# A change to a kernel

A Trainium2 kernel in raw Bass. Each change is traced through the code before it is run; then its result is given, and at the end why.

## The inputs

From the reference program:

~~~python
D_MODEL = 1024
BATCH = 1
SEQ = 2048
DEPTH = 1
DEC_BATCH = 8
DEC_SEQ = 8
PAST_LEN = 16384
PAGE_SIZE = 128
MIX_WIDTH = D_MODEL
CONV_DIM = MIX_WIDTH // 2
CONV_GROUPS = 8
CONV_W = 3
HGRN_DIM = MIX_WIDTH - CONV_DIM
HGRN_HEAD_DIM = 128
HGRN_HEADS = HGRN_DIM // HGRN_HEAD_DIM
HGRN_CHUNK = 64
IN_PROJ_DIM = 3 * CONV_DIM + 4 * HGRN_DIM
N_GROUPS = 4
EXPERTS_PER_GROUP = 8
N_EXPERTS = N_GROUPS * EXPERTS_PER_GROUP
TOP_K = 2
D_EXPERT = D_MODEL // 4
MOE_BLOCK = 128
LN_EPS = 1e-5
RMS_EPS = 1e-6
DEEPNORM_ALPHA = (2 * DEPTH) ** 0.25
DEEPNORM_BETA = (8 * DEPTH) ** -0.25
kernel_name = "hymba_conv_hgrn2_hmoe_deepnorm_step"
_drawn_inputs = setup_inputs
def setup_inputs(seed: int = 0) -> dict:
    key = jax.random.key(seed)
    ks = jax.random.split(key, 20)
    f32 = jnp.float32
    nrm = lambda k, shape, s: jax.random.normal(k, shape, f32) * s
    return {
        "x_prompt": nrm(ks[0], (BATCH, SEQ, D_MODEL), 1.0),
        "x_sample": nrm(ks[1], (DEC_BATCH, DEC_SEQ, D_MODEL), 1.0),
        "state_conv": nrm(ks[2], (DEPTH, DEC_BATCH, CONV_W - 1, CONV_DIM), 1.0),
        "state_hgrn": nrm(ks[3], (DEPTH, DEC_BATCH, HGRN_HEADS, HGRN_HEAD_DIM, HGRN_HEAD_DIM), 0.5),
        "c_prompt": nrm(ks[4], (BATCH, D_MODEL), 1.0),
        "c_sample": nrm(ks[5], (DEC_BATCH, D_MODEL), 1.0),
        "hgrn_lb_logits": nrm(ks[6], (DEPTH, HGRN_DIM), 0.5),
        "w_mod": nrm(ks[7], (DEPTH, D_MODEL, 6 * D_MODEL), 0.5 * D_MODEL ** -0.5),
        "b_mod": nrm(ks[8], (DEPTH, 6 * D_MODEL), 0.02),
        "w_in": nrm(ks[9], (DEPTH, D_MODEL, IN_PROJ_DIM), D_MODEL ** -0.5),
        "conv_w": nrm(ks[10], (DEPTH, CONV_W, CONV_DIM), CONV_W ** -0.5),
        "gnorm_w": 1.0 + nrm(ks[11], (DEPTH, HGRN_HEAD_DIM), 0.02),
        "w_out": nrm(ks[12], (DEPTH, MIX_WIDTH, D_MODEL), DEEPNORM_BETA * MIX_WIDTH ** -0.5),
        "ln_g": 1.0 + nrm(ks[13], (DEPTH, 2, D_MODEL), 0.02),
        "ln_b": nrm(ks[14], (DEPTH, 2, D_MODEL), 0.02),
        "w_router_group": nrm(ks[15], (DEPTH, D_MODEL, N_GROUPS), D_MODEL ** -0.5),
        "w_router_expert": nrm(ks[16], (DEPTH, D_MODEL, N_EXPERTS), D_MODEL ** -0.5),
        "w_e_gate": nrm(ks[17], (DEPTH, N_EXPERTS, D_MODEL, D_EXPERT), D_MODEL ** -0.5),
        "w_e_up": nrm(ks[18], (DEPTH, N_EXPERTS, D_MODEL, D_EXPERT), D_MODEL ** -0.5),
        "w_e_down": nrm(ks[19], (DEPTH, N_EXPERTS, D_EXPERT, D_MODEL), DEEPNORM_BETA * D_EXPERT ** -0.5),
    }
def setup_inputs(seed=0):
    import zlib
    import numpy as np
    out = dict(_drawn_inputs(seed))
    spreads = {}
    factors = {'state_hgrn': 6.848, 'gnorm_w': 112.337, 'state_conv': 4.267}
    for name, (base, spread) in spreads.items():
        noise = np.random.default_rng([zlib.crc32(name.encode()), seed]).standard_normal(out[name].shape)
        drawn = base * np.exp(spread * noise) if base else spread * noise
        out[name] = __import__('jax').numpy.asarray(drawn.astype(out[name].dtype))
    for name, factor in factors.items():
        out[name] = (out[name] * factor).astype(out[name].dtype)
    return out
~~~

## The kernel

This version passes the check below. Parts that the changes do not touch are left out, as marked.

~~~python
from contextlib import ExitStack
import numpy as np
import concourse.bass as bass
from concourse import mybir
P = 128
D = 1024
KT = D // P
SEQ = 2048
DEC_B = 8
DEC_L = 8
NSAMP = DEC_B * DEC_L
NTOK = SEQ + NSAMP
# ... lines 13 to 30 left out
TILES = SEQ // P + 1
CAP = (TILES) * P
RAW = 3
LN_EPS = 1e-5
RMS_EPS = 1e-6
ALPHA = 2.0 ** 0.25
# ... lines 37 to 52 left out
def wait_apart(eng, sem, value, tick):
    eng.wait_ge(sem, value)
    eng.sem_inc(tick, 1)
def row_bcast(row, parts):
    return row.partition_broadcast(parts)
def modulation_phase(nc, io, keep, scr):
# ... lines 59 to 62 left out
    with ExitStack() as ctx:
        sb = lambda name, shape, dt=F32: ctx.enter_context(nc.sbuf_tensor(name, shape, dt))
        ps = lambda name, shape: ctx.enter_context(nc.psum_tensor(name, shape, F32))
        sem = lambda name: ctx.enter_context(nc.semaphore(name))
# ... lines 67 to 91 left out
        with nc.Block() as block:
            @block.sync
            def _(sp):
                sp.dma_start(c_rows[0:1, :], io["c_prompt"]).then_inc(c_in, 16)
                sp.dma_start(c_rows[1:NROW, :], io["c_sample"]).then_inc(c_in, 16)
                for s in range(2):
                    sp.dma_start(w_ring[:, s], wv[:, :, bass.ds(s * 512, 512)]).then_inc(w_in[s], 16)
                with sp.Fori(1, NCHUNK // 2) as i:
                    for s in range(2):
                        sp.wait_ge(prod, 2 * i + s - 1)
                        sp.dma_start(w_ring[:, s], wv[:, :, bass.ds(i * 1024 + s * 512, 512)]).then_inc(w_in[s], 16)
                sp.wait_ge(evac, NCHUNK + 2)
                sp.dma_start(scr["mod"], mod[:, :]).then_inc(mod_out, 16)
# ... lines 105 to 182 left out
            def _(dve):
                dve.sem_inc(evac, 2)
# ... lines 185 to 191 left out
                dve.tensor_tensor(lbt[:, 1, :], lbt[:, 0, :], lbt[:, 0, :], ALU.subtract).then_inc(lb_d, 1)
# ... lines 193 to 220 left out
                with dve.Fori(0, NCHUNK // 2) as i:
                    for s in range(2):
                        dve.wait_ge(prod, 2 * i + s + 1)
                        dve.tensor_tensor(mod[:, bass.ds(i * 1024 + s * 512, 512)], ps_m[s][0:NROW, :],
                                          b_rows[:, bass.ds(i * 1024 + s * 512, 512)], ALU.add).then_inc(evac, 1)
# ... lines 226 to 229 left out
def mixer_phase(nc, io, keep, scr, outs):
# ... lines 231 to 233 left out
    with ExitStack() as ctx:
        sb = lambda name, shape, dt=F32: ctx.enter_context(nc.sbuf_tensor(name, shape, dt))
        ps = lambda name, shape: ctx.enter_context(nc.psum_tensor(name, shape, F32))
        sem = lambda name: ctx.enter_context(nc.semaphore(name))
# ... lines 238 to 283 left out
        tick = sem("tick")
        x_in = sem("x_in")
# ... lines 286 to 324 left out
        with nc.Block() as block:
            @block.sync
            def _(sp):
                def load_tile(u, h, j):
                    wait_apart(sp, lo_done, NT * u + (lag[j] + RC), tick)
                    sp.dma_start(w_raw[:, j % WS], wv[:, :, bass.ds(h * P + UNIT_COLS[j], P)]).then_inc(raw_in[j % WS], 16)
# ... lines 331 to 350 left out
            def _(act):
# ... lines 352 to 364 left out
                act.sem_inc(u_rdy, 2)
# ... lines 366 to 421 left out
            def _(pool):
                def load_x(seg):
                    pool.dma_start(x_rows[:, :, :], io["x_prompt"][0, bass.ds(seg * SP_TOK, SP_TOK), :]
                                 .rearrange("(t p) d -> p t d", p=P)).then_inc(x_in, 16)
                    pool.dma_start(xs_rows[:, :], io["x_sample"].rearrange("b l d -> (b l) d")[bass.ds(seg * SS_TOK, SS_TOK), :]).then_inc(x_in, 16)
                pool.sem_inc(yc_rdy, 1)
                pool.sem_inc(s1_rdy, 1)
                pool.sem_inc(yr_rdy, 1)
                pool.sem_inc(stored, 1)
                ss_off = SEQ
                load_x(0)
                def segment(seg):
                    with pool.Fori(0, HEADS) as h:
# ... lines 435 to 446 left out
                        pool.tensor_tensor(o_r[:, :], o_ms[:, :], keep["neg_half"][:, 0:NCH + 1], ALU.pow).then_inc(o_rs, 1)
# ... lines 448 to 463 left out
                        pool.sem_inc(stored, 1)
# ... lines 465 to 470 left out
            def _(pe):
                for s in range(2):
                    pe.sem_inc(pr_free[s], 1)
                    pe.sem_inc(pa_free[s], 1)
                pe.sem_inc(pt_free, 1)
                pe.sem_inc(po_free, 1)
                pe.sem_inc(proj_done, RC)
                with pe.Fori(0, SEGS) as seg:
                    pe.wait_ge(x_in, 32 * seg + 32)
# ... lines 480 to 604 left out
            def _(dve):
                def split_lo(u, j):
                    dve.wait_ge(hi_done, NT * u + (j + 1))
                    dve.tensor_tensor(w_lo[:, j % WS], w_raw[:, j % WS], w_hi[:, j % WS].bitcast(F32), ALU.subtract).then_inc(lo_done, 1)
# ... lines 609 to 623 left out
                dve.sem_inc(lo_done, RC)
                dve.sem_inc(gates, 1)
# ... lines 626 to 630 left out
                with dve.Fori(0, SEGS) as seg:
                    for k in range(KT):
# ... lines 633 to 636 left out
                        dve.tensor_tensor(u_lo[:, k, :], u_f[:, k % 2, :], u_hi[:, k, :].bitcast(F32), ALU.subtract).then_inc(u_rdy, 1)
                    with dve.Fori(0, HEADS) as h:
# ... lines 639 to 643 left out
                        dve.tensor_scalar(wl0[:, :], f_sig[:, :], par[:, 1:2], par[:, 0:1], ALU.mult, ALU.add).then_inc(pr_free[0], 1)
# ... lines 645 to 671 left out
                        dve.sem_inc(pt_free, 1)
                        dve.wait_ge(ev, 6 * u + 4)
                        dve.sem_inc(pr_free[0], 1)
# ... lines 675 to 695 left out
                        dve.sem_inc(pt_free, 1)
                        split_next(u, 5)
                        dve.wait_ge(ev, 6 * u + 5)
                        dve.sem_inc(pr_free[0], 1)
# ... lines 700 to 703 left out
                        dve.sem_inc(a_rdy, 1)
# ... lines 705 to 713 left out
                        dve.sem_inc(pa_free[1], 1)
# ... lines 715 to 723 left out
                        dve.sem_inc(s_rdy, 1)
                        dve.tensor_copy(state[:, bass.ds(h, 1), :].rearrange("p a v -> p (a v)"), s_chain[:, NCH, :]).then_inc(pt_free, 1)
# ... lines 726 to 737 left out
                        dve.sem_inc(pa_free[0], 1)
                        dve.sem_inc(po_free, 1)
                        dve.tensor_reduce(o_ss[:, :], o_sq[:, :, :], axis=AX.X, op=ALU.add)
                        dve.drain()
                        dve.tensor_scalar(o_ms[:, :], o_ss[:, :], 1.0 / P, RMS_EPS, ALU.mult, ALU.add).then_inc(o_mean, 1)
# ... lines 743 to 746 left out
                        dve.sem_inc(pr_free[1], 1)
# ... lines 748 to 771 left out
                dve.sem_inc(fin, 1)
# ... lines 773 to 776 left out
def output_phase(nc, io, keep, scr):
    WO_RING = 4
    ident, neg_half, logits = keep["ident"], keep["neg_half"], keep["logits"]
    T = TILES
    LAST = T - 1
    with ExitStack() as ctx:
        sb = lambda name, shape, dt=F32: ctx.enter_context(nc.sbuf_tensor(name, shape, dt))
        ps = lambda name, shape: ctx.enter_context(nc.psum_tensor(name, shape, F32))
        sem = lambda name: ctx.enter_context(nc.semaphore(name))
# ... lines 786 to 799 left out
        x1 = sb("x1", [P, 2, D])
        u2 = sb("u2", [P, 2, D])
        u2T = sb("u2T", [P, KT, P])
        stats = sb("stats", [P, 2, 6])
        mv = sb("mv", [P, 2])
        ve = sb("ve", [P, 1])
        rstd = sb("rstd", [P, 1])
# ... lines 807 to 813 left out
        mod_in, ln_in, rt_in = sem("mod2_in"), sem("ln_in"), sem("rt_in")
        wo_in = [sem("wo_in%d" % k) for k in range(WO_RING)]
        y_in = [sem("y_in0"), sem("y_in1")]
        x_in = [sem("x2_in0"), sem("x2_in1")]
        wo_h, wo_l, y_h, y_l = sem("wo_h"), sem("wo_l"), sem("y_h"), sem("y_l")
        bc_ps, bc_ev = sem("bc_ps"), sem("bc_ev")
        prod, z_rdy, var_rdy, rs_rdy, x1_rdy, u2_rdy = (sem(n) for n in ("prod2", "z_rdy", "var_rdy", "rs_rdy", "x1_rdy", "u2_rdy"))
# ... lines 821 to 824 left out
        tick = sem("tick2")
# ... lines 826 to 829 left out
        def rows_of(t):
            return NSAMP if isinstance(t, int) and t == LAST else P
        with nc.Block() as block:
            @block.sync
            def _(sp):
                sp.dma_start(mod_rows[:, :], scr["mod"][:, 2 * D:5 * D]).then_inc(mod_in, 16)
                for k in range(WO_RING):
                    sp.dma_start(wo_raw[:, k], wov[:, k]).then_inc(wo_in[k], 16)
                def load(t, s):
                    n = rows_of(t)
                    sp.dma_start(y_raw[:, s, :, 0:n], yv[:, :, bass.ds(t * P, n)]).then_inc(y_in[s], 16)
                    src = xs if n < P else xp[bass.ds(t * P, n), :]
                    sp.dma_start(x_t[0:n, s, :], src).then_inc(x_in[s], 16)
# ... lines 843 to 847 left out
                def again(t, s):
                    sp.wait_ge(y_l, t - 1)
                    wait_apart(sp, z_rdy, t - 1, tick)
                    load(t, s)
                with sp.Fori(1, LAST // 2) as i:
                    for s in range(2):
                        again(i * 2 + s, s)
                again(LAST, 0)
            @block.scalar
            def _(act):
                act.dma_start(w_rt[:, :, 0:NG], io["w_router_group"][0].rearrange("(k p) n -> p k n", p=P)).then_inc(rt_in, 16)
                act.dma_start(w_rt[:, :, NG:NG + NE], io["w_router_expert"][0].rearrange("(k p) n -> p k n", p=P)).then_inc(rt_in, 16)
                act.dma_start(ln1[:, 0, :], row_bcast(io["ln_g"][0, 0], P)).then_inc(ln_in, 16)
                act.dma_start(ln1[:, 1, :], row_bcast(io["ln_b"][0, 0], P)).then_inc(ln_in, 16)
                def hi(t, s, n_in):
                    n = rows_of(t)
                    act.wait_ge(y_in[s], n_in)
                    act.activation(y_hi[:, s, :, 0:n], y_raw[:, s, :, 0:n], ACT.Copy).then_inc(y_h, 1)
                def to_sb(t):
                    n = rows_of(t)
                    act.wait_ge(uT_ps, t + 1)
                    act.activation(u2T[:, :, 0:n], px[:, :].rearrange("p (k t) -> p k t", k=KT)[:, :, 0:n], ACT.Copy).then_inc(uT_sb, 1)
                for n in range(12):
                    act.wait_ge(bc_ps, n + 1)
                    v, hf, p_ = n // 2 % 3, n % 2, n < 6
                    dst = (mod_p if p_ else mod_s)[:, v, hf * 512:(hf + 1) * 512]
                    act.activation(dst, pm[n % 2][0:(P if p_ else NSAMP), 0:512], ACT.Identity, bias=0.0 if v != 2 else 1.0).then_inc(bc_ev, 1)
# ... lines 875 to 885 left out
                with act.Fori(1, (LAST - 2) // 2) as i:
# ... lines 887 to 890 left out
                act.wait_ge(prod, LAST - 1)
                hi(LAST, 0, 16 * (LAST // 2) + 16)
                for t in range(LAST - 3, T):
                    to_sb(t)
            @block.gpsimd
            def _(pool):
# ... lines 897 to 900 left out
                pool.memset(logits[:, LAST, :], 0.0)
                pool.drain().then_inc(consts, 1)
                pool.wait_ge(zr_rdy, 1)
                pool.dma_start(scr["u2"][NTOK:NTOK + 1, :], zero_row[:, :]).then_inc(zr_out, 16)
                pool.wait_ge(fill_rdy, 1)
                pool.dma_start(scr["list"].rearrange("(p s) c -> p (s c)", p=P), fill[:, :, :].rearrange("p s c -> p (s c)")).then_inc(fill_out, 16)
                pool.wait_ge(ln_in, 32)
                pool.wait_ge(bc_ev, 12)
                def tile(t, s, i):
                    n = rows_of(t)
                    m = mod_s if n < P else mod_p
                    pool.wait_ge(var_rdy, t + 1)
                    pool.tensor_tensor(rstd[0:n, :], ve[0:n, :], neg_half[0:n, 0:1], ALU.pow).then_inc(rs_rdy, 1)
                    pool.wait_ge(x1_rdy, t + 1)
                    pool.dma_start(scr["x1"][bass.ds(t * P, n), :], x1[0:n, s, :]).then_inc(x1_out[s], 16)
                    if not (isinstance(t, int) and t < 2):
                        wait_apart(pool, u2_out[s], 16 * i, tick)
                        wait_apart(pool, uT_ps, t - 1, tick)
                    pool.tensor_tensor(u2[0:n, s, :], x1[0:n, s, :], m[0:n, 2, :], ALU.mult).then_inc(scaled, 1)
                    wait_apart(pool, scaled, t + 1, tick)
                    pool.tensor_tensor(u2[0:n, s, :], u2[0:n, s, :], m[0:n, 1, :], ALU.add).then_inc(u2_rdy, 1)
                    wait_apart(pool, u2_rdy, t + 1, tick)
                    pool.dma_start(scr["u2"][bass.ds(t * P, n), :], u2[0:n, s, :]).then_inc(u2_out[s], 16)
                tile(0, 0, 0)
                tile(1, 1, 0)
                with pool.Fori(1, LAST // 2) as i:
                    tile(2 * i, 0, i)
                    tile(2 * i + 1, 1, i)
                tile(LAST, 0, LAST // 2)
                for s in range(2):
                    n_out = 16 * (LAST // 2 + (1 - s))
# ... lines 932 to 936 left out
            def _(pe):
                pe.wait_ge(mod_in, 16)
                for n in range(12):
                    v, hf, p_ = n // 2 % 3, n % 2, n < 6
                    if n >= 2:
                        pe.wait_ge(bc_ev, n - 1)
                    sel = keep["sel_p"] if p_ else keep["sel_s"]
                    pe.matmul(pm[n % 2][0:(P if p_ else NSAMP), 0:512], sel[:, :],
                              mod_rows[:, v * D + hf * 512:v * D + (hf + 1) * 512], start=True, stop=True).then_inc(bc_ps, 1)
                pe.wait_ge(wo_l, KT)
                pe.wait_ge(bc_ev, 12)
                pe.wait_ge(rt_in, 32)
                def project(t, s):
                    n = rows_of(t)
                    pe.wait_ge(y_l, t + 1)
                    if not (isinstance(t, int) and t < 2):
                        pe.wait_ge(z_rdy, t - 1)
# ... lines 954 to 960 left out
                def route(t, s):
                    n = rows_of(t)
                    pe.wait_ge(u2_rdy, t + 1)
                    if not (isinstance(t, int) and t < 1):
# ... lines 965 to 969 left out
                    if not (isinstance(t, int) and t < 1):
# ... lines 971 to 979 left out
                with pe.Fori(2, LAST // 2) as i:
# ... lines 981 to 983 left out
                project(LAST, 0)
                for t in range(LAST - 2, T):
                    route(t, t % 2)
            @block.vector
            def _(dve):
                def lo(t, s):
                    n = rows_of(t)
                    dve.wait_ge(y_h, t + 1)
                    dve.tensor_tensor(y_lo[:, s, :, 0:n], y_raw[:, s, :, 0:n], y_hi[:, s, :, 0:n].bitcast(F32), ALU.subtract).then_inc(y_l, 1)
                def norm(t, s, i):
                    n = rows_of(t)
# ... lines 995 to 998 left out
                    dve.wait_ge(x_in[s], 16 * i + 16)
                    dve.scalar_tensor_tensor(z2[0:n, :], x_t[0:n, s, :], ALPHA, z[0:n, :], ALU.mult, ALU.add)
                    dve.drain().then_inc(z_rdy, 1)
                    for a in range(2):
                        dve.bn_stats(stats[0:n, a, :], z2[0:n, a * 512:(a + 1) * 512])
                    dve.drain()
                    dve.bn_aggr(mv[0:n, :], stats[0:n, :, :])
                    dve.drain()
                    dve.tensor_scalar(ve[0:n, :], mv[0:n, 1:2], LN_EPS, None, ALU.add).then_inc(var_rdy, 1)
                    dve.wait_ge(rs_rdy, t + 1)
                    dve.tensor_scalar(z[0:n, :], z2[0:n, :], mv[0:n, 0:1], rstd[0:n, :], ALU.subtract, ALU.mult)
# ... lines 1010 to 1012 left out
                    if not (isinstance(t, int) and t < 2):
                        wait_apart(dve, x1_out[s], 16 * i, tick)
                        wait_apart(dve, u2_rdy, t - 1, tick)
                    dve.tensor_tensor(x1[0:n, s, :], z2[0:n, :], ln1[0:n, 1, :], ALU.add).then_inc(x1_rdy, 1)
                def keep_logits(t):
                    n = rows_of(t)
                    dve.wait_ge(lg_ps, t + 1)
                    dst = logits[0:n, bass.ds(t, 1), :].rearrange("p a c -> p (a c)")
# ... lines 1021 to 1024 left out
                dve.tensor_scalar(fill[:, :, 1], slot_i[:, :], 2 * NTOK, None, ALU.add)
                dve.drain().then_inc(fill_rdy, 1)
                for k in range(KT):
                    dve.wait_ge(wo_h, k + 1)
                    dve.tensor_tensor(wo_lo[:, k], wo_raw[:, k % WO_RING], wo_hi[:, k].bitcast(F32), ALU.subtract).then_inc(wo_l, 1)
                lo(0, 0)
                lo(1, 1)
                dve.wait_ge(bc_ev, 12)
                dve.wait_ge(ln_in, 32)
# ... lines 1034 to 1038 left out
                with dve.Fori(1, (LAST - 2) // 2) as i:
# ... lines 1040 to 1043 left out
                norm(LAST - 2, 0, LAST // 2 - 1)
                lo(LAST, 0)
                keep_logits(LAST - 3)
                norm(LAST - 1, 1, LAST // 2 - 1)
                keep_logits(LAST - 2)
                norm(LAST, 0, LAST // 2)
                keep_logits(LAST - 1)
                keep_logits(LAST)
def gate_up_w(buf, s):
    return buf[:, bass.ds(s, 1), 0:KT * 2 * DE].rearrange("p a (k c f) -> p (a k) c f", k=KT, c=2)
def load_gate_up(eng, io, keep, e, s):
    for c, (w, landed) in enumerate((("w_e_gate", "wg_in"), ("w_e_up", "wu_in"))):
        eng.dma_start(gate_up_w(keep["gu_raw"], s)[:, :, c, :],
                      io[w][0, bass.ds(e, 1)].rearrange("e (k p) f -> p (e k) f", p=P)).then_inc(keep[landed], 16)
def load_down(eng, io, keep, e, s):
    eng.dma_start(keep["dn_w"][:, bass.ds(s, 1), :].rearrange("p a (k n) -> p (a k) n", k=DE // P),
                  io["w_e_down"][0, bass.ds(e, 1)].rearrange("e (k p) n -> p (e k) n", p=P)).then_inc(keep["wd_in"], 16)
def routing_phase(nc, io, keep, scr):
    ones, tri, logits = keep["ones"], keep["tri"], keep["logits"]
    blk_tab, exp_tab = keep["blk_tab"], keep["exp_tab"]
    T = TILES
    LAST = T - 1
    with ExitStack() as ctx:
        sb = lambda name, shape, dt=F32: ctx.enter_context(nc.sbuf_tensor(name, shape, dt))
        ps = lambda name, shape: ctx.enter_context(nc.psum_tensor(name, shape, F32))
        sem = lambda name: ctx.enter_context(nc.semaphore(name))
        gmax, gsum, psel, gidx = (sb(n, [P, T]) for n in ("gmax", "gsum", "psel", "gidx"))
        gd, gs1, gs2, gr, ge, gq = (sb(n, [P, T, NG]) for n in ("gd", "gs1", "gs2", "gr", "ge", "gq"))
        lem, lem2, eq1, oh1, oh2, posf, tmp = (sb(n, [P, T, NE]) for n in ("lem", "lem2", "eq1", "oh1", "oh2", "posf", "tmp"))
        mm = sb("mm", [P, T, NE])
        m1, m2, e1, dm, w1, w2 = (sb(n, [P, T]) for n in ("m1", "m2", "e1", "dm", "w1", "w2"))
        valid = sb("valid", [P, T])
        base = sb("base", [P, T + 1, NE])
        dest_f = sb("dest_f", [P, T, 2])
        dest = sb("dest", [P, T, 2], I32)
        rows = sb("rows", [P, T, 2, 4], I32)
# ... lines 1080 to 1097 left out
        def rows_of(t):
            return NSAMP if t == LAST else P
        with nc.Block() as block:
            @block.sync
            def _(sp):
# ... lines 1103 to 1108 left out
                sp.dma_start(scr["tab"], tab_i[:, :]).then_inc(tab_out, 16)
                sp.wait_ge(tab_out, 16)
                sp.dma_start(blk_tab[:, :], scr["tab"].rearrange("(a g) c -> a (g c)", a=1)).then_inc(tab_in, 16)
# ... lines 1112 to 1121 left out
            def _(pool):
                pool.iota(rows[:, :, 0, 0], pattern=[[P, T]], base=0, channel_multiplier=1)
                pool.iota(rows[:, :, 1, 0], pattern=[[P, T]], base=0, channel_multiplier=1)
                pool.iota(rows[:, :, 0, 1], pattern=[[2 * P, T]], base=0, channel_multiplier=2)
                pool.iota(rows[:, :, 1, 1], pattern=[[2 * P, T]], base=1, channel_multiplier=2)
# ... lines 1127 to 1133 left out
                pool.memset(valid[NSAMP:P, LAST:T], 0.0)
                pool.drain().then_inc(consts, 1)
                pool.wait_ge(rows_rdy, 1)
                for t in range(T):
                    n = rows_of(t)
                    for k in range(2):
                        pool.indirect_dma_start(scr["list"], bass.IndirectOffsetOnAxis(ap=dest[0:n, t, k:k + 1], axis=0),
                                                rows[0:n, t, k, :], None).then_inc(sc_out, 16)
                pool.wait_ge(sc_out, 16 * 2 * T)
            @block.tensor
            def _(pe):
# ... lines 1145 to 1147 left out
                n2 = T * NE - n1
# ... lines 1149 to 1153 left out
            def _(dve):
                dve.wait_ge(consts, 1)
                def over(ap, n):
                    return ap.rearrange("p (t a) -> p t a", a=1).broadcast_to([P, T, n])
                def const(ap, n):
                    return ap.rearrange("p (a j) -> p a j", a=1).broadcast_to([P, T, n])
# ... lines 1160 to 1162 left out
                dve.tensor_tensor(gd[:, :, :], lg, over(gmax[:, :], NG), ALU.subtract)
# ... lines 1164 to 1172 left out
                dve.tensor_scalar(gq[:, :, :], gq[:, :, :], -1.0, BIG, ALU.add, ALU.mult)
                dve.drain()
                pen = gq[:, :, :].rearrange("p t (g a) -> p (t g) a", a=1).broadcast_to([P, T * NG, EPG])
                dve.tensor_copy(tmp[:, :, :], le)
                dve.drain()
                dve.tensor_tensor(lem[:, :, :].rearrange("p t (g e) -> p (t g) e", e=EPG),
                                  tmp[:, :, :].rearrange("p t (g e) -> p (t g) e", e=EPG), pen, ALU.add)
# ... lines 1180 to 1184 left out
                dve.tensor_reduce(gsum[:, :], ge[:, :, :], axis=AX.X, op=ALU.add)
# ... lines 1186 to 1199 left out
                dve.scalar_tensor_tensor(lem2[:, :, :], oh1[:, :, :], -BIG, lem[:, :, :], ALU.mult, ALU.add)
                dve.drain()
                top(lem2, m2, oh2)
                dve.tensor_tensor(dm[:, :], m1[:, :], m2[:, :], ALU.subtract)
                dve.drain().then_inc(r_dve, 1)
                dve.tensor_tensor(tmp[:, :, :], oh1[:, :, :], oh2[:, :, :], ALU.add)
# ... lines 1206 to 1214 left out
                for t in range(T):
                    dve.tensor_tensor(base[:, t + 1, :], base[:, t, :], pm[1][:, t * NE:(t + 1) * NE], ALU.add)
                    dve.drain()
                dve.tensor_tensor(posf[:, :, :].rearrange("p t e -> p (t e)"), pm[0][:, 0:T * NE],
                                  base[:, 0:T, :].rearrange("p t e -> p (t e)"), ALU.add)
                dve.drain()
                for k, oh in enumerate((oh1, oh2)):
                    dve.tensor_tensor(tmp[:, :, :], posf[:, :, :], oh[:, :, :], ALU.mult)
                    dve.drain()
                    dve.tensor_reduce(dest_f[:, :, k], tmp[:, :, :], axis=AX.X, op=ALU.add)
# ... lines 1225 to 1227 left out
                dve.tensor_tensor(cnt[:, :], base[:, T, :], ecap[:, :], ALU.subtract)
                dve.drain()
                dve.tensor_scalar(cnt[:, :], cnt[:, :], float(P - 1), None, ALU.add)
# ... lines 1231 to 1243 left out
                while step < NE:
                    dve.tensor_copy(cum[:, 1 - src, 0:step], cum[:, src, 0:step])
                    dve.tensor_tensor(cum[:, 1 - src, step:NE], cum[:, src, step:NE], cum[:, src, 0:NE - step], ALU.add)
# ... lines 1247 to 1253 left out
                dve.tensor_tensor(exp_tab[:, NE:NE + 1], exp_tab[:, NE:NE + 1], odd[:, :], ALU.add)
                dve.tensor_scalar(cmp_[:, :], cum[:, src, :], pidx[:, :], None, ALU.is_le)
                dve.drain()
                dve.tensor_reduce(eg[:, :], cmp_[:, :], axis=AX.X, op=ALU.add)
                dve.tensor_tensor(cmp2[:, :], cmp_[:, :], nb[:, :], ALU.mult)
                dve.drain()
                dve.tensor_reduce(gst[:, :], cmp2[:, :], axis=AX.X, op=ALU.add)
                dve.tensor_scalar(tab_f[:, 0:1], eg[:, :], float(NE - 1), None, ALU.min)
                dve.drain()
                dve.tensor_tensor(gst[:, :], pidx[:, :], gst[:, :], ALU.subtract)
                dve.tensor_scalar(eg[:, :], eg[:, :], float(CAP // P), None, ALU.mult)
                dve.drain()
                dve.tensor_tensor(tab_f[:, 1:2], eg[:, :], gst[:, :], ALU.add)
# ... lines 1267 to 1269 left out
def expert_phase(nc, io, keep, scr):
# ... lines 1271 to 1276 left out
    AHEAD = 4
    RING = 8
    MAXB = 2 * TILES + NE
    with ExitStack() as ctx:
        sb = lambda name, shape, dt=F32: ctx.enter_context(nc.sbuf_tensor(name, shape, dt))
        ps = lambda name, shape: ctx.enter_context(nc.psum_tensor(name, shape, F32))
        sem = lambda name: ctx.enter_context(nc.semaphore(name))
# ... lines 1284 to 1297 left out
        py = ps("py", [P, 1024])
# ... lines 1299 to 1305 left out
        tick = sem("tick3")
        def slot(buf, s, lo, hi):
            return buf[:, bass.ds(s, 1), lo:hi].rearrange("p a w -> p (a w)")
        def blocks_before(eng, e):
            return eng.value_load(exp_tab[0:1, bass.ds(e, 1)], min_val=0, max_val=MAXB)
        def expert_loop(eng, split_gu, block_work):
            def expert(e, gu_next):
                first = blocks_before(eng, e)
                last = eng.snap(eng.value_load(exp_tab[0:1, bass.ds(e + 1, 1)], min_val=1, max_val=MAXB) - 1)
                with eng.If_lt(eng.to_reg(first), eng.to_reg(last)):
                    with eng.Fori(first, last) as g:
# ... lines 1317 to 1320 left out
            with eng.Fori(0, NE - 2) as e:
# ... lines 1322 to 1324 left out
        with nc.Block() as block:
            @block.sync
            def _(sp):
                def gate_up(e, s):
                    if not (isinstance(e, int) and e < RAW):
# ... lines 1330 to 1333 left out
                def down(e, s):
                    if not (isinstance(e, int) and e < RAW):
# ... lines 1336 to 1342 left out
                with sp.Fori(4, NE) as e:
# ... lines 1344 to 1347 left out
            def _(pool):
                total = blocks_before(pool, NE)
                def place(buf, i):
                    return buf[:, bass.ds(i, 1), :].rearrange("p a c -> p (a c)")
                def fetch_ids(b, at_ring):
                    at = pool.value_load(blk_tab[0:1, bass.ds(2 * b + 1, 1)], min_val=0, max_val=(NE + 1) * (CAP // P) - 1)
                    pool.dma_start(place(ids_ring, at_ring), scr["list"][bass.ds(at * P, P), :]).then_inc(ids_in, 16)
                def gather(b, at_ring, half):
                    pool.tensor_copy(ids_now[:, :], place(ids_ring, at_ring)).then_inc(kept, 1)
                    wait_apart(pool, kept, b + 1, tick)
                    pool.indirect_dma_start(xg[:, half, :], None, scr["u2"],
# ... lines 1359 to 1368 left out
                def block(g, half):
                    ahead = g + AHEAD
                    wait_apart(pool, ids_in, 16 * ahead + 16, tick)
                    fetch_ids(ahead + 1, (ahead + 1) % RING)
                    wait_apart(pool, xg_in, 16 * ahead, tick)
                    wait_apart(pool, xT_ps, ahead - 1, tick)
                    gather(ahead, ahead % RING, half)
                    if not (isinstance(g, int) and g == 0):
# ... lines 1377 to 1380 left out
                    pool.indirect_dma_start(scr["y2"], bass.IndirectOffsetOnAxis(ap=ids_cur[:, 1:2], axis=0), y_sb[:, :], None).then_inc(y_out, 16)
                block(0, 0)
                block(1, 1)
                with pool.Fori(2, total, 2) as g:
# ... lines 1385 to 1390 left out
            def _(act):
                def split_gu(e, a, last=None):
                    s, r = (e, e) if isinstance(e, int) else (act.snap(e % 2), act.snap(e % RAW))
# ... lines 1394 to 1416 left out
                act.sem_inc(y_rdy, 1)
# ... lines 1418 to 1426 left out
            def _(dve):
                def split_gu(e, a, last=None):
                    s, r = (e, e) if isinstance(e, int) else (dve.snap(e % 2), dve.snap(e % RAW))
                    lo, hi = a * (WG // 2), (a + 1) * (WG // 2)
                    dve.wait_ge(gu_h, 2 * e + (a + 1))
                    dve.tensor_tensor(slot(gu_lo, s, lo, hi), slot(gu_raw, r, lo, hi),
                                      slot(gu_hi, s, lo, hi).bitcast(F32), ALU.subtract).then_inc(gu_l, 1)
                def x_evac(b):
                    dve.wait_ge(x_h, b + 1)
                    dve.tensor_tensor(x_lo[:, :, :], px[:, :].rearrange("p (k t) -> p k t", k=KT), x_hi[:, :, :].bitcast(F32), ALU.subtract).then_inc(x_l, 1)
                def gate(b):
# ... lines 1438 to 1441 left out
                def block_work(g, gu_next):
                    gate(g + 1)
# ... lines 1444 to 1451 left out
                gate(0)
# ... lines 1453 to 1455 left out
            def _(pe):
                total = blocks_before(pe, NE)
                def expert_of(b):
                    return pe.value_load(blk_tab[0:1, bass.ds(2 * b, 1)], min_val=0, max_val=NE - 1)
                def transposes(b, half):
                    pe.wait_ge(xg_in, 16 * b + 16)
                    if not (isinstance(b, int) and b == 0):
# ... lines 1463 to 1466 left out
                def gate_up(b, e, s):
                    pe.wait_ge(gu_l, 2 * e + 1)
                    pe.wait_ge(x_l, b + 1)
                    if not (isinstance(b, int) and b == 0):
# ... lines 1471 to 1474 left out
                        for m, (x, w) in enumerate(((x_hi, gu_hi), (x_hi, gu_lo), (x_lo, gu_hi))):
                            last = pe.matmul(ph[:, :], x[:, k, :], slot(w, s, k * GU, (k + 1) * GU),
                                             start=(k == 0 and m == 0), stop=(k == KT - 1 and m == 2))
                    last.then_inc(gu, 1)
                pe.sem_inc(dn, 1)
                transposes(0, 0)
                gate_up(0, 0, 0)
                transposes(1, 1)
                def block_step(g, half):
                    e_now, e_next = expert_of(g), expert_of(g + 1)
                    s_down, s_next = pe.snap(e_now % RAW), pe.snap(e_next % 2)
                    gate_up(g + 1, e_next, s_next)
                    pe.wait_ge(h_rdy, g + 1)
                    for k in range(KD):
                        last = pe.transpose(pht[:, k * P:(k + 1) * P], hh[:, k * P:(k + 1) * P], ident[:, :])
                    last.then_inc(hT, 1)
                    transposes(g + 2, half)
                    pe.wait_ge(hT_sb, g + 1)
                    pe.wait_ge(wd_in, 16 * e_now + 16)
                    pe.wait_ge(y_rdy, g + 1)
                    for k in range(KD):
                        for hf in range(2):
                            at = k * D + hf * 512
                            last = pe.matmul(py[:, hf * 512:(hf + 1) * 512], hhT[:, k, :], slot(dn_w, s_down, at, at + 512),
                                             start=(k == 0), stop=(k == KD - 1))
                    last.then_inc(dn, 1)
                with pe.Fori(0, total, 2) as g:
                    block_step(g, 0)
                    block_step(pe.snap(g + 1), 1)
# ... lines 1504 to 1509 stand in the diff
        sem = lambda name: ctx.enter_context(nc.semaphore(name))
        mod_rows = sb("mod_rows4", [1 + DEC_B, D])
# ... lines 1512 to 1546 stand in the diff
                sp.dma_start(mod_rows[:, :], scr["mod"][:, 5 * D:6 * D]).then_inc(mod_in, 16)
# ... lines 1548 to 1561 stand in the diff
                    act.activation((gate_p if p_ else gate_s)[:, hf * 512:(hf + 1) * 512],
# ... lines 1563 to 1587 stand in the diff
                for n in range(4):
                    p_, hf = n < 2, n % 2
                    if n >= 2:
                        pe.wait_ge(bc_ev, n - 1)
                    sel = keep["sel_p"] if p_ else keep["sel_s"]
                    pe.matmul(pg[hf][0:(P if p_ else NSAMP), :], sel[:, :], mod_rows[:, hf * 512:(hf + 1) * 512],
# ... lines 1594 to 1624 stand in the diff
        "y": nc.dram_tensor("y_scratch", [2 * HEADS, P, NTOK], F32).ap(),
        "x1": nc.dram_tensor("x1_scratch", [NTOK, D], F32).ap(),
        "u2": nc.dram_tensor("u2_scratch", [NTOK + 1, D], F32).ap(),
        "list": nc.dram_tensor("list_scratch", [(NE + 1) * CAP, 4], I32).ap(),
        "tab": nc.dram_tensor("tab_scratch", [P, 2], I32).ap(),
        "y2": nc.dram_tensor("y2_scratch", [2 * NTOK + P, D], F32).ap(),
    }
    with ExitStack() as ctx:
        sb = lambda name, shape, dt=F32: ctx.enter_context(nc.sbuf_tensor(name, shape, dt))
        keep = {
            "ident": sb("ident", [P, P]),
            "ones": sb("ones", [P, P]),
            "tri": sb("tri", [P, P]),
            "sel_p": sb("sel_p", [1 + DEC_B, P]),
            "sel_s": sb("sel_s", [1 + DEC_B, NSAMP]),
            "neg_half": sb("neg_half", [P, 8]),
        }
        with ExitStack() as mctx:
            mb = lambda name, shape, dt=F32: mctx.enter_context(nc.sbuf_tensor(name, shape, dt))
            keep.update({
                "ident_i": mb("ident_i", [P, P], I32),
                "bmask": mb("bmask", [SS_TOK, SB]),
                "lmask": mb("lmask", [P, LEVELS, NCH * CH // 2], I32),
                "modT": mb("modT", [P, 2 * KT, 1 + DEC_B]),
                "head_par": mb("head_par", [P, HEADS, 6]),
                "A": mb("A", [P, NCH, CH]),
                "A_s": mb("A_s", [SS_TOK, SS_TOK]),
                "state": mb("state", [P, HEADS, P]),
                "conv_carry": mb("conv_carry", [P, HEADS, 2]),
                "conv_state_s": mb("conv_state_s", [P, HEADS, 2 * DEC_B]),
            })
            modulation_phase(nc, io, keep, scr)
            mixer_phase(nc, io, keep, scr, outs)
# ... lines 1658 to 1662 left out
        output_phase(nc, io, keep, scr)
        with ExitStack() as ectx:
            for name, slots, width, dt in (("gu_raw", RAW, 2 * KT * DE, F32), ("gu_hi", 2, 2 * KT * DE, F32R),
                                           ("gu_lo", 2, 2 * KT * DE, F32R), ("dn_w", RAW, DE // P * D, F32)):
                keep[name] = ectx.enter_context(nc.sbuf_tensor("w_" + name, [P, slots, width], dt))
            for name in ("wg_in", "wu_in", "wd_in"):
                keep[name] = ectx.enter_context(nc.semaphore(name))
            routing_phase(nc, io, keep, scr)
            expert_phase(nc, io, keep, scr)
        combine_phase(nc, io, keep, scr, outs)
# ... lines 1673 to 1686 left out
~~~

## The check

Each version is built for the chip and then run in the instruction-level simulator with its race detector on. The run must end, and the outputs must be finite and agree with the reference within bounds. A version can fail by a data race, a semaphore race, a deadlock, NaN or inf, wrong values, a read of memory that it has not written, or a refusal by the build. The simulator fills memory that was never written with NaN and refuses most reads of bytes that still belong to an earlier tile. The race detector takes semaphore waits and drains, with what follows from them, as order. Queue order serves between TensorE's matmuls and transposes, except in the row-tile case below; on another engine it does not order a compute instruction's write after an earlier compute instruction's read, whatever the distance. It also counts as data races, when nothing orders them, two engines on one PSUM bank and 32-partition quadrant, reads included; two matmuls from different row tiles of one tiling mode into one bank and quadrant; and two Pool instructions in which different Q7 cores both read or both write the same 16 partitions, the cores being counted from each operand's start partition. A wait on an engine's compute instruction covers its earlier compute instructions. Most reads of SBUF or PSUM bytes last written under another tensor's name are refused, padding included.

## Change 1, to the kernel above

~~~diff
--- before.py
+++ after.py
@@ -1504,6 +1504,7 @@
 def combine_phase(nc, io, keep, scr, outs):
     T = TILES
     LAST = T - 1
+    R = 4
     with ExitStack() as ctx:
         sb = lambda name, shape, dt=F32: ctx.enter_context(nc.sbuf_tensor(name, shape, dt))
         ps = lambda name, shape: ctx.enter_context(nc.psum_tensor(name, shape, F32))
@@ -1512,35 +1513,39 @@
         gate_p = sb("gate_p", [P, D])
         gate_s = sb("gate_s", [NSAMP, D])
         ln2 = sb("ln2", [P, 2, D])
-        x1 = sb("x1_t", [P, 2, D])
-        y2 = sb("y2_t", [P, 2, 2, D])
-        ysum = sb("ysum", [P, 2, D])
-        ga = sb("ga", [P, 2, D])
+        x1 = sb("x1_t", [P, R, D])
+        y2 = sb("y2_t", [P, R, 2, D])
+        ga = sb("ga", [P, R, D])
         z = sb("z4", [P, 2, D])
-        zn = sb("zn4", [P, 2, D])
-        o1 = sb("o1", [P, 2, D])
-        o = sb("o_t", [P, 2, D])
+        zg = sb("zg", [P, D])
+        o = sb("o_t", [P, R, D])
         stats = sb("stats4", [P, 2, 6])
-        mv = sb("mv4", [P, 2])
-        ve = sb("ve4", [P, 1])
-        rstd = sb("rstd4", [P, 1])
+        mv = sb("mv4", [P, 2, 2])
+        ve = sb("ve4", [P, 2])
+        rstd = sb("rstd4", [P, 2])
         pg = [ps("pg0", [P, 512]), ps("pg1", [P, 512])]
         mod_in, ln_in = sem("mod4_in"), sem("ln4_in")
-        x_in = [sem("x4_in0"), sem("x4_in1")]
-        y_in = [sem("y4_in0"), sem("y4_in1")]
-        bc_ps, bc_ev, ysum_rdy, z_rdy, var_rdy, rs_rdy, o1_rdy, o_rdy = (
-            sem(n + "4") for n in ("bc_ps", "bc_ev", "ysum_rdy", "z_rdy", "var_rdy", "rs_rdy", "o1_rdy", "o_rdy"))
-        o_out = [sem("o_out0"), sem("o_out1")]
-        o_free = sem("o_free")
+        x_in = [sem("x4_in%d" % s) for s in range(R)]
+        y_in = [sem("y4_in%d" % s) for s in range(R)]
+        o_out = [sem("o_out%d" % s) for s in range(R)]
+        bc_ps, bc_ev, ysum_rdy, ga_rdy, z_rdy, var_rdy, rs_rdy, o_rdy = (
+            sem(n + "4") for n in ("bc_ps", "bc_ev", "ysum_rdy", "ga_rdy", "z_rdy", "var_rdy", "rs_rdy", "o_rdy"))
         tick = sem("tick4")
         op, os_ = outs[0][0], outs[1].rearrange("b l d -> (b l) d")
         def rows_of(t):
             return NSAMP if isinstance(t, int) and t == LAST else P
-        def tiles(eng, body):
-            with eng.Fori(0, LAST // 2) as i:
-                for s in range(2):
-                    body(2 * i + s, s, i)
-            body(LAST, 0, LAST // 2)
+        def tiles(eng, body, ahead=None):
+            def both(i, s, t):
+                if ahead and not (isinstance(t, int) and t == LAST):
+                    ahead(t + 1, (s + 1) % R, i + (s + 1) // R)
+                body(t, s, i)
+            if ahead:
+                ahead(0, 0, 0)
+            with eng.Fori(0, LAST // R - 1) as i:
+                for s in range(R):
+                    both(i, s, i * R + s)
+            for t in range(LAST - R, T):
+                both(t // R, t % R, t)
         with nc.Block() as block:
             @block.sync
             def _(sp):
@@ -1548,14 +1553,13 @@
                 def load(t, s, i):
                     n = rows_of(t)
                     wait_apart(sp, z_rdy, t + 1, tick)
+                    sp.dma_start(y2[0:n, s, :, :], scr["y2"][bass.ds(t * 2 * P, 2 * n), :].rearrange("(p k) d -> p k d", k=2)).then_inc(y_in[s], 16)
                     sp.dma_start(x1[0:n, s, :], scr["x1"][bass.ds(t * P, n), :]).then_inc(x_in[s], 16)
-                    sp.dma_start(y2[0:n, s, :, :], scr["y2"][bass.ds(t * 2 * P, 2 * n), :].rearrange("(p k) d -> p k d", k=2)).then_inc(y_in[s], 16)
                 tiles(sp, load)
             @block.scalar
             def _(act):
                 act.dma_start(ln2[:, 0, :], row_bcast(io["ln_g"][0, 1], P)).then_inc(ln_in, 16)
                 act.dma_start(ln2[:, 1, :], row_bcast(io["ln_b"][0, 1], P)).then_inc(ln_in, 16)
-                act.sem_inc(o_free, 2)
                 for n in range(4):
                     p_, hf = n < 2, n % 2
                     act.wait_ge(bc_ps, n + 1)
@@ -1563,25 +1567,27 @@
                                    pg[hf][0:(P if p_ else NSAMP), :], ACT.Copy).then_inc(bc_ev, 1)
                 def store(t, s, i):
                     n = rows_of(t)
-                    wait_apart(act, o_rdy, t + 3, tick)
+                    wait_apart(act, o_rdy, t + 1, tick)
                     act.dma_start(os_ if n < P else op[bass.ds(t * P, n), :], o[0:n, s, :]).then_inc(o_out[s], 16)
-                    wait_apart(act, o_out[s], 16 * i + 16, tick)
-                    act.sem_inc(o_free, 1)
                 tiles(act, store)
+                for s in range(R):
+                    act.wait_ge(o_out[s], 16 * (LAST // R + (1 if s == 0 else 0)) + 16)
             @block.gpsimd
             def _(pool):
-                pool.wait_ge(ln_in, 32)
-                def work(t, s, i):
+                pool.wait_ge(bc_ev, 4)
+                def weigh(t, s, i):
                     n = rows_of(t)
+                    gate = gate_s if n < P else gate_p
                     wait_apart(pool, y_in[s], 16 * i + 16, tick)
                     wait_apart(pool, z_rdy, t + 1, tick)
-                    pool.tensor_tensor(ysum[0:n, s, :], y2[0:n, s, 0, :], y2[0:n, s, 1, :], ALU.add).then_inc(ysum_rdy, 1)
+                    pool.tensor_tensor(ga[0:n, s, :], y2[0:n, s, 0, :], y2[0:n, s, 1, :], ALU.add).then_inc(ysum_rdy, 1)
+                    wait_apart(pool, ysum_rdy, t + 1, tick)
+                    pool.tensor_tensor(ga[0:n, s, :], ga[0:n, s, :], gate[0:n, :], ALU.mult).then_inc(ga_rdy, 1)
+                def root(t, s, i):
+                    n, h = rows_of(t), s % 2
                     wait_apart(pool, var_rdy, t + 1, tick)
-                    pool.tensor_tensor(rstd[0:n, :], ve[0:n, :], keep["neg_half"][0:n, 0:1], ALU.pow).then_inc(rs_rdy, 1)
-                    wait_apart(pool, o1_rdy, t + 1, tick)
-                    wait_apart(pool, o_free, t + 1, tick)
-                    pool.tensor_tensor(o[0:n, s, :], o1[0:n, s, :], ln2[0:n, 1, :], ALU.add).then_inc(o_rdy, 1)
-                tiles(pool, work)
+                    pool.tensor_tensor(rstd[0:n, h:h + 1], ve[0:n, h:h + 1], keep["neg_half"][0:n, 0:1], ALU.pow).then_inc(rs_rdy, 1)
+                tiles(pool, root, weigh)
             @block.tensor
             def _(pe):
                 pe.wait_ge(mod_in, 16)
@@ -1594,31 +1600,30 @@
                               start=True, stop=True).then_inc(bc_ps, 1)
             @block.vector
             def _(dve):
-                dve.sem_inc(z_rdy, 2)
-                dve.wait_ge(bc_ev, 4)
+                dve.sem_inc(z_rdy, R)
+                for s in range(R):
+                    dve.sem_inc(o_out[s], 16)
                 dve.wait_ge(ln_in, 32)
-                def work(t, s, i):
-                    n = rows_of(t)
-                    gate = gate_s if n < P else gate_p
-                    dve.wait_ge(ysum_rdy, t + 1)
-                    dve.tensor_tensor(ga[0:n, s, :], ysum[0:n, s, :], gate[0:n, :], ALU.mult)
-                    dve.drain()
-                    dve.wait_ge(x_in[s], 16 * i + 16)
-                    dve.scalar_tensor_tensor(z[0:n, s, :], x1[0:n, s, :], ALPHA, ga[0:n, s, :], ALU.mult, ALU.add)
+                def measure(t, s, i):
+                    n, h = rows_of(t), s % 2
+                    wait_apart(dve, ga_rdy, t + 1, tick)
+                    wait_apart(dve, x_in[s], 16 * i + 16, tick)
+                    dve.scalar_tensor_tensor(z[0:n, h, :], x1[0:n, s, :], ALPHA, ga[0:n, s, :], ALU.mult, ALU.add)
                     dve.drain().then_inc(z_rdy, 1)
                     for a in range(2):
-                        dve.bn_stats(stats[0:n, a, :], z[0:n, s, a * 512:(a + 1) * 512])
-                    dve.drain()
-                    dve.bn_aggr(mv[0:n, :], stats[0:n, :, :])
-                    dve.drain()
-                    dve.tensor_scalar(ve[0:n, :], mv[0:n, 1:2], LN_EPS, None, ALU.add).then_inc(var_rdy, 1)
-                    dve.wait_ge(rs_rdy, t + 1)
-                    dve.tensor_scalar(zn[0:n, s, :], z[0:n, s, :], mv[0:n, 0:1], rstd[0:n, :], ALU.subtract, ALU.mult)
-                    dve.drain()
-                    dve.wait_ge(o_rdy, t + 1)
-                    dve.tensor_tensor(o1[0:n, s, :], zn[0:n, s, :], ln2[0:n, 0, :], ALU.mult).then_inc(o1_rdy, 1)
-                dve.sem_inc(o_rdy, 2)
-                tiles(dve, work)
+                        dve.bn_stats(stats[0:n, a, :], z[0:n, h, a * 512:(a + 1) * 512])
+                    dve.drain()
+                    dve.bn_aggr(mv[0:n, h, :], stats[0:n, :, :])
+                    dve.drain()
+                    dve.tensor_scalar(ve[0:n, h:h + 1], mv[0:n, h, 1:2], LN_EPS, None, ALU.add).then_inc(var_rdy, 1)
+                def normalise(t, s, i):
+                    n, h = rows_of(t), s % 2
+                    dve.scalar_tensor_tensor(zg[0:n, :], z[0:n, h, :], mv[0:n, h, 0:1], ln2[0:n, 0, :], ALU.subtract, ALU.mult)
+                    wait_apart(dve, rs_rdy, t + 1, tick)
+                    wait_apart(dve, o_out[s], 16 * i + 16, tick)
+                    dve.drain()
+                    dve.scalar_tensor_tensor(o[0:n, s, :], zg[0:n, :], rstd[0:n, h:h + 1], ln2[0:n, 1, :], ALU.mult, ALU.add).then_inc(o_rdy, 1)
+                tiles(dve, normalise, measure)
 def build(nc, io, outs):
     scr = {
         "mod": nc.dram_tensor("mod_scratch", [1 + DEC_B, 6 * D], F32).ap(),
~~~

### Trace

1. Hunks in order.
- `R = 4` is added. `x1`, `y2`, `ga`, `o` become four slots. `ysum`, `zn`, `o1` go. `zg` is new, with one slot `[P, D]`. `z` keeps two slots. `mv`, `ve`, `rstd` get two halves.
- Semaphores: `x_in`, `y_in`, `o_out` are lists of four. `ga_rdy` is new. `o1_rdy` and `o_free` go.
- `tiles` gains `ahead`, loops of R and a Python tail.
- SP: `load` issues y2 before x1.
- ACT: `store` waits `o_rdy` at t + 1, and final waits on `o_out[s]` are added.
- Pool: body `root`, ahead `weigh`; start wait is `bc_ev` 4.
- DVE: body `normalise`, ahead `measure`; pre-increments `z_rdy` by 4 and each `o_out[s]` by 16.

2. Loop coverage. TILES is 17 and LAST is 16. `Fori(0, LAST // R - 1)` runs i = 0, 1, 2, so t = 0..11. The tail `range(LAST - R, T)` runs 12..16 with i = t // 4 and s = t % 4, and t = 16 gets slot 0, i = 4. The ahead call at t = 3 gives (4, 0, 1), at 11 gives (12, 0, 3), and at 15 gives (16, 0, 4). At t = 16 `not (isinstance(t, int) and t == LAST)` is false, so only the body runs. Every tile is visited once by both parts.

3. Loads. Can load 4 overwrite slot 0 too soon? It waits `z_rdy` >= 5, which is the initial 4 plus measure(0). That increment sits on a drain after the `z` instruction, which read `x1` and `ga` of slot 0. Measure(0) itself waited `ga_rdy` 1, which comes after both Pool instructions, so `y2` was read too. Load 16 waits 17, that is measure(12). Slot 0 takes five DMAs, reaching 80, and measure(16) waits 16*4+16 = 80. The counts agree, and no second DMA on one slot's semaphore is in flight before the first has been waited for.

4. Pool `weigh`. The write of `ga[.., s, :]` at t = 4 needs measure(0)'s read done, and `wait_apart(pool, z_rdy, t + 1, tick)` gives 5. The multiply reads `ga` behind `wait_apart(pool, ysum_rdy, t + 1, tick)`, so the Trainium skill's GPSIMD warning that consecutive Pool instructions are no barrier is met. All operands start at partition 0, hence each core keeps its own partitions. `gate` is written by ACT, and Pool now waits `bc_ev` 4. Pool no longer reads `ln2`, so dropping its `ln_in` wait is harmless; DVE keeps `ln_in` 32 and no longer reads the gates.

5. Deadlock? Pool order is weigh 0, weigh 1, root 0, weigh 2, root 1. DVE order is measure 0, measure 1, normalise 0, measure 2, normalise 1. Measure(1) needs weigh 1, which comes before root 0. Root 0 needs only measure 0. Weigh 4 needs measure 0. Weigh 16 needs measure 12, long past. No cycle appears.

6. `ve` and `rstd` halves. Root(2) writes `rstd[:, 0]`, read by normalise(0). It waits `var_rdy` 3 from measure(2), which DVE issues after normalise(0), and that wait covers earlier instructions. Measure(2) writes `ve[:, 0]` read by root(0); DVE waited `rs_rdy` 1 inside normalise(0). Both hold.

7. Output slots. `o_out[s]` starts at 16. Normalise(0) waits 16; normalise(4) waits 32, so store 0 must have landed. Store(t) waits `o_rdy` t + 1, incremented only by DVE. The DVE pre-increment precedes the first store through `o_rdy`. ACT's last waits are 16*5+16 = 96 for s = 0 (16 plus five stores) and 80 for the others (16 plus four). They match. The Trainium skill's DMA page says a DMA semaphore should be 0 at its first DMA use, and here it is 16. This is ordered and counted, but it departs from that advice, and no printed line shows the build or simulator objecting.

8. Values and operand legality. (z − mean)·g, then ·rstd + b, is the same layer norm. The scalars `mv[0:n, h, 0:1]` and `rstd[0:n, h:h + 1]` are [n, 1] fp32. All SBUF inputs start in quadrant 0. Growth is 20 KiB per partition, with the expert buffers already released; the large tensors here sum to about 112 KiB, far from the limit.

9. DVE against itself, steady state. The order is normalise(t−1), measure(t+1), normalise(t).
- `z` half h: read by normalise(t)'s first instruction, then rewritten by measure(t+2). The `dve.drain()` inside normalise(t) stands between.
- `mv` half h: the same drain serves.
- `stats`: `bn_aggr` reads it, followed by a drain before the next `bn_stats`.
- `zg`: normalise(t−1)'s second instruction reads it and normalise(t)'s first writes it. Here only the drains in measure(t+1) stand between. At t = 1 that is measure(2), with three drains.

10. Does every trip have that measure in between? Take the tail. At t = 15 DVE issues measure(16), then normalise(15): write `zg`, waits, drain, then `scalar_tensor_tensor(o[0:n, s, :], zg[0:n, :], ...)` reading `zg[0:128]`, incrementing `o_rdy`. At t = 16, step 2 showed that `ahead` is skipped. The very next DVE instruction is normalise(16)'s `scalar_tensor_tensor(zg[0:n, :], z[0:n, h, :], ...)`, writing `zg[0:64]`. No wait and no drain lies between them: normalise's drain comes after this write, and normalise(15)'s came before the read. `o_rdy` 16 is waited for by ACT only, and nothing from ACT returns to DVE before this write; the `o_out[0]` wait comes later. `zg` has one slot, so the bytes overlap on partitions 0..63.

11. Could something else order that pair? The check states that on an engine other than TensorE queue order does not order a compute instruction's write after an earlier compute instruction's read. The loop-to-tail seam (11 to 12) is fine, since measure(13) comes before normalise(12). Only the pair 15/16 is bare, and it is bare on every schedule.

12. Weighing. Counts, slots, values and space hold. One certain fault remains: the unordered write of `zg` in normalise(16) after its read in normalise(15). The pre-incremented DMA semaphore is a lesser, uncertain concern. The forecast is a data race on `zg` in the combine phase's last tile.

Verdict before the run: it fails with a data race (chance of passing: 6 in 100).

### Result

The version failed with a data race.

~~~text
RaceCondition: Single-core race (core 0)
WRITE(zg) without proper synchronization with prior op READ(zg) which is DVE instruction #1936, but this WRITE is only synchronized with DVE instructions through #1935.
Prior Instruction I-5263 : DVE TensorScalarPtr out=[dt.float32@o_t_set+3072:[[4096, 128], [1, 1024]]] in=[dt.float32@zg_set:[[1024, 128], [1, 1024]], dt.float32@rstd4_set+1:[[2, 128], [1, 1]], dt.float32@ln2_set+1024:[[2048, 128], [1, 1024]]] op0=AluOpType.mult reverse0=False op1=AluOpType.add reverse1=False apply_transpose=False is_tensor_scalar_addr=False is_scalar_tensor_tensor=True is_tensor_tensor_scan=False negate_second_output=False  update:S[o_rdy4]++1
Current Instruction I-5264 : DVE TensorScalarPtr out=[dt.float32@zg_set:[[1024, 64], [1, 1024]]] in=[dt.float32@z4_set:[[2048, 64], [1, 1024]], dt.float32@mv4_set:[[4, 64], [1, 1]], dt.float32@ln2_set:[[2048, 64], [1, 1024]]] op0=AluOpType.subtract reverse0=False op1=AluOpType.mult reverse1=False apply_transpose=False is_tensor_scalar_addr=False is_scalar_tensor_tensor=True is_tensor_tensor_scan=False negate_second_output=False 
~~~

## Trying a fix

Steps 10 and 11 found this: I-5264, the 64-row write of `zg` in `normalise` at t = 16, follows I-5263, the 128-row read at t = 15, DVE #1936, ordered only through #1935. The repair supplies a drain between them, needed only at the last tile.

~~~diff
--- before.py
+++ after.py
@@ -1619,4 +1619,6 @@
                 def normalise(t, s, i):
                     n, h = rows_of(t), s % 2
+                    if n < P:
+                        dve.drain()
                     dve.scalar_tensor_tensor(zg[0:n, :], z[0:n, h, :], mv[0:n, h, 0:1], ln2[0:n, 0, :], ALU.subtract, ALU.mult)
                     wait_apart(dve, rs_rdy, t + 1, tick)
~~~

`n < P` holds only at t = 16, so the new drain falls right after the read at t = 15 and before the conflicting write; earlier tiles keep the drains of `measure` between. No count, slot or space total changes, and a drain waits for no other engine, so no deadlock is added. The remaining risk is a second fault hidden behind this one, with the pre-incremented `o_out` semaphores the likeliest place, though their counts agree. Chance of passing: 90 in 100.

The patched version passed the check.

The run confirms that the drain under `if n < P:` cures the fault and that no other showed behind it; the patched version was not run on a chip. The drain is added only at t = 16. The pair needs order, and a drain is not the only way to supply it: a `dve.wait_ge(o_rdy, 16)` at the same place should also order the pair, though no run tested it.

## Why change 1 failed

The deciding rule is the check's: outside TensorE, queue order does not order a compute instruction's write after an earlier compute instruction's read, whatever the distance. Before the change, `zn` had two slots, and each `work` ran several drains before it wrote one, the last tile included.

On a chip, harm is unlikely (not run): the Trainium skill calls VectorE's queue strict FIFO, and its measured same-engine hazard is a stale read after a write.

The trace in hindsight. Steps 9 to 11 decided it, and they hold: step 9 saw that only `measure`'s drains guard `zg`, and step 10 found that `ahead` is skipped at t = 16. Recounted: 20 KiB growth (72 to 92 KiB in the working buffers), 112 KiB with gates, `ln2` and `mod_rows`, final waits of 96 and 80 on `o_out`, 80 on slot 0's `y_in`. The patch changes none of these. Step 7's doubt about a DMA semaphore that starts at 16 is settled for the checker only, since the patched version keeps those lines; the Trainium skill's advice that it be 0 at first DMA use remains open for a chip.

To carry over. When a software-pipelined loop lets one stage's drains guard the other stage's single-slot scratch buffer, check the final trip, where the look-ahead stage is skipped and two bodies stand back to back on the same engine.
